# A change to a kernel

A Trainium2 kernel in Tile. Each change is traced through the code before it is run; then its result is given, and at the end why.

## The inputs

From the reference program:

~~~python
D_MODEL = 1024
BATCH = 1
SEQ = 1024
DEPTH = 1
D_RNN = D_MODEL
RNN_HEADS = 8
RNN_BLOCK = D_RNN // RNN_HEADS
RNN_CONV = 4
RG_C = 8.0
ATT_HEADS = 8
HEAD_DIM = 128
ATT_WIDTH = ATT_HEADS * HEAD_DIM
Q_BLOCK = 128
D_FF = 3 * D_MODEL
FFN_CONV = 3
EPS = 1e-6
IN_SPLITS = (D_RNN, D_RNN, ATT_WIDTH, ATT_WIDTH, ATT_WIDTH, D_MODEL, D_MODEL)
D_IN = sum(IN_SPLITS)
kernel_name = "hybrid_rglru_stickbreak_adaln_convffn"
_drawn_inputs = setup_inputs
def setup_inputs(seed: int = 0) -> dict:
    key = jax.random.key(seed)
    ks = jax.random.split(key, 24)
    n = jax.random.normal
    L, D = DEPTH, D_MODEL
    u = jax.random.uniform(ks[10], (L, D_RNN), minval=0.9, maxval=0.999)
    a0 = u ** (1.0 / RG_C)
    lam = jnp.log(a0) - jnp.log1p(-a0)
    return {
        "x": n(ks[0], (BATCH, SEQ, D), jnp.float32),
        "c": n(ks[1], (BATCH, D), jnp.float32),
        "ada_w": n(ks[2], (L, D, 6 * D), jnp.float32) * (0.5 * D ** -0.5),
        "ada_b": n(ks[3], (L, 6 * D), jnp.float32) * 0.01,
        "norm1_g": 1.0 + 0.05 * n(ks[4], (L, D), jnp.float32),
        "w_in": n(ks[5], (L, D, D_IN), jnp.float32) * D ** -0.5,
        "conv_w": n(ks[6], (L, RNN_CONV, D_RNN), jnp.float32) * RNN_CONV ** -0.5,
        "conv_b": n(ks[7], (L, D_RNN), jnp.float32) * 0.01,
        "rg_wa": n(ks[8], (L, RNN_HEADS, RNN_BLOCK, RNN_BLOCK), jnp.float32) * RNN_BLOCK ** -0.5,
        "rg_ba": n(ks[9], (L, D_RNN), jnp.float32) * 0.01,
        "rg_wx": n(ks[11], (L, RNN_HEADS, RNN_BLOCK, RNN_BLOCK), jnp.float32) * RNN_BLOCK ** -0.5,
        "rg_bx": n(ks[12], (L, D_RNN), jnp.float32) * 0.01,
        "rg_lambda": lam.astype(jnp.float32),
        "q_norm_g": 1.0 + 0.05 * n(ks[13], (L, HEAD_DIM), jnp.float32),
        "k_norm_g": 1.0 + 0.05 * n(ks[14], (L, HEAD_DIM), jnp.float32),
        "w_out": n(ks[15], (L, D, D), jnp.float32) * D ** -0.5,
        "norm2_g": 1.0 + 0.05 * n(ks[16], (L, D), jnp.float32),
        "ffn_up": n(ks[17], (L, D, 2 * D_FF), jnp.float32) * D ** -0.5,
        "ffn_conv_w": n(ks[18], (L, FFN_CONV, 2 * D_FF), jnp.float32) * FFN_CONV ** -0.5,
        "ffn_conv_b": n(ks[19], (L, 2 * D_FF), jnp.float32) * 0.01,
        "ffn_down": n(ks[20], (L, D_FF, D), jnp.float32) * D_FF ** -0.5,
    }
def setup_inputs(seed=0):
    import zlib
    import numpy as np
    out = dict(_drawn_inputs(seed))
    spreads = {}
    factors = {'ada_b': 2.856,
     'conv_b': 5.451,
     'rg_ba': 64.0,
     'rg_bx': 25.317,
     'q_norm_g': 8.0,
     'k_norm_g': 8.0,
     'ffn_conv_b': 8.0}
    for name, (base, spread) in spreads.items():
        noise = np.random.default_rng([zlib.crc32(name.encode()), seed]).standard_normal(out[name].shape)
        drawn = base * np.exp(spread * noise) if base else spread * noise
        out[name] = __import__('jax').numpy.asarray(drawn.astype(out[name].dtype))
    for name, factor in factors.items():
        out[name] = (out[name] * factor).astype(out[name].dtype)
    return out
~~~

## The kernel

This version passes the check below. Parts that the changes do not touch are left out, as marked.

~~~python
import math
from contextlib import ExitStack
import concourse.bass as bass
import concourse.tile as tile
from concourse import mybir
from concourse._compat import with_exitstack
from concourse.masks import make_identity
F32 = mybir.dt.float32
F32R = mybir.dt.float32r
I32 = mybir.dt.int32
BF16 = mybir.dt.bfloat16
AF = mybir.ActivationFunctionType
ALU = mybir.AluOpType
P = 128
S = 1024
D = 1024
NB = D // P
H2 = 512
HEADS = 8
DFF = 3072
NF = DFF // P
NK = NF // 2
EPS = 1e-6
RG_C = 8.0
COLS = [("g1", 8), ("cb", 8), ("ba", 8), ("bx", 8), ("lam", 8), ("g2", 8), ("gq", 1), ("gk", 1), ("cw", 32),
        ("ab", 48), ("fb", 48), ("fw", 144)]
BUFS = {"raw": 2, "wh": 4, "wl": 4, "pre": 4, "beta": 3, "sg": 4}
WHOLE = (5, 7)
AHEAD = 2000
@with_exitstack
def trunk(ctx, tc, x, x_t, c, cols, ada_t, w_in, rg_w, w_out, ffn_up, ffn_down, out):
    nc = tc.nc
    out = out[0]
    mm = nc.tensor.matmul
    act = nc.scalar.activation
    tt = nc.vector.tensor_tensor
    stt = nc.vector.scalar_tensor_tensor
    tsc = nc.vector.tensor_scalar
    cst = ctx.enter_context(tc.tile_pool(name="cst", bufs=1))
    A = ctx.enter_context(tc.tile_pool(name="A", bufs=32))
    B = ctx.enter_context(tc.tile_pool(name="B", bufs=8))
    W = ctx.enter_context(tc.tile_pool(name="W", bufs=2))
    def atile(name):
        return A.tile([P, H2], F32R, tag="a", name=name)
    def btile(name):
        return B.tile([P, S], F32, tag="b", name=name)
    def lo_of(out_, full, hi_):
        return tt(out=out_, in0=full, in1=hi_.bitcast(F32), op=ALU.subtract)
    ident = cst.tile([P, P], F32, name="ident")
    make_identity(nc, ident)
    sel = W.tile([P, 4, P], F32, tag="raw", name="sel").rearrange("p k m -> p (k m)")[:, :256].rearrange("p (a b) -> p a b", a=16)
# ... lines 52 to 54 left out
    selr = cst.tile([P, 16, 16], F32R, name="selr")
    nc.vector.tensor_copy(selr, sel)
    par = cst.tile([P, sum(k for _, k in COLS)], F32, name="par")
    nc.sync.dma_start(par, cols)
    mod = cst.tile([P, 48], F32, name="mod")
# ... lines 60 to 63 left out
    def col(name, j=0, k=1):
        return par[:, first[name] + j:first[name] + j + k]
    one = ExitStack()
    pp = one.enter_context(tc.tile_pool(name="m1p", bufs=1, space=bass.MemoryType.PSUM))
    cb = one.enter_context(tc.tile_pool(name="cb", bufs=1)).tile([P, D], F32, name="cb")
    gqs = cst.tile([P, 1], F32, name="gqs")
    def rsqrt(pool, src, p, n, scale, name):
        size = max(n, P) if pool is m1 else n
        m, r, t = (pool.tile([P, size], F32, tag=f"rs_{k}", name=f"{name}{k}", bufs=1)[:p, :n] for k in "mrt")
        y = pool.tile([P, size], I32, tag="rs_y", name=name + "y", bufs=1)[:p, :n]
        tsc(out=m, in0=src, scalar1=scale, scalar2=EPS, op0=ALU.mult, op1=ALU.add)
        tsc(out=y, in0=m.bitcast(I32), scalar1=1, scalar2=None, op0=ALU.logical_shift_right)
        tsc(out=y, in0=y, scalar1=-1.0, scalar2=float(0x5F3759DF), op0=ALU.mult, op1=ALU.add)
        cur = y.bitcast(F32)
        for _ in range(3):
            stt(out=t, in0=cur, scalar=-0.5, in1=cur, op0=ALU.mult, op1=ALU.mult)
            tt(out=t, in0=t, in1=m, op=ALU.mult)
            stt(out=r, in0=t, scalar=1.5, in1=cur, op0=ALU.add, op1=ALU.mult)
            cur = r
        return r
    hi = [[None, None] for _ in range(NB)]
    lo = [[None, None] for _ in range(NB)]
    s1 = cst.tile([P, NB], F32, name="s1")
    s2 = cst.tile([P, NB], F32, name="s2")
    sp8 = cst.tile([P, NB], F32, name="sp8")
    nsp8 = cst.tile([P, NB], F32, name="nsp8")
    m1 = one.enter_context(tc.tile_pool(name="m1", bufs=1))
    def wsplit(w, j, n, name, ahead=AHEAD, lo_eng=None):
        kk = 4 // n
        parts = []
        with tc.high_priority(offset=ahead):
            for i in range(NB // kk):
                raw = W.tile([P, kk, n * P], F32, tag="raw", name=f"{name}r{i}", bufs=2)
                for b in range(n):
                    nc.sync.dma_start(raw[:, :, b * P:(b + 1) * P], w[j + b, :, kk * i:kk * i + kk, :])
                wh = W.tile([P, kk, n * P], F32R, tag="wh", name=f"{name}h{i}", bufs=4)
                wl = W.tile([P, kk, n * P], F32R, tag="wl", name=f"{name}l{i}", bufs=4)
                nc.scalar.copy(wh, raw)
                (lo_eng or nc.vector).tensor_tensor(out=wl, in0=raw, in1=wh.bitcast(F32), op=ALU.subtract)
                parts.append((wh, wl))
        return parts
    def dot(t, n):
        stt(out=t, in0=t, scalar=1.0, in1=cb, op0=ALU.mult, op1=ALU.mult, accum_out=mod[:, n:n + 1])
    def modulate(t, n):
        dot(t, n)
        tt(out=mod[:, n:n + 1], in0=mod[:, n:n + 1], in1=col("ab", n), op=ALU.add)
    def halves(t, hf):
        return t[:, hf * H2:(hf + 1) * H2]
    def gemm(acc, parts, hi, lo, hfs, ks=range(NB)):
        for k in ks:
            wh, wl = parts[k // 4]
            for i, (w, r) in enumerate(((wh, hi), (wh, lo), (wl, hi))):
                for hf in hfs:
                    mm(acc[hf], w[:, k % 4], r[k][hf], start=(k == 0 and i == 0), stop=(k == NB - 1 and i == 2))
    ab1 = cst.tile([P, NB], F32, name="ab1")
    nc.vector.tensor_scalar_add(ab1, col("ab", 8, 8), 1.0)
    ada_rows = ada_t.rearrange("(n p) k -> n p k", p=P)
    def load_modulation(j):
        if j % 4 < 2:
            both = m1.tile([P, 2, D], F32, tag=("vh", "vl")[j % 4], name=f"ada{j}")
            sc, sh = both[:, 0], both[:, 1]
        else:
            sc, sh = (m1.tile([P, D], F32, tag=tag, name=f"ada{n}", bufs=2) for tag, n in (("al", 8 + j), ("ah", j)))
        nc.sync.dma_start(sc, ada_rows[8 + j])
        nc.sync.dma_start(sh, ada_rows[j])
        return sc, sh
    def scale_shift(j, sc, sh):
        dot(sc, 8 + j)
        dot(sh, j)
        stt(out=s1[:, j:j + 1], in0=mod[:, 8 + j:9 + j], scalar=ab1[:, j:j + 1], in1=col("g1", j),
            op0=ALU.add, op1=ALU.mult)
        tt(out=mod[:, j:j + 1], in0=mod[:, j:j + 1], in1=col("ab", j), op=ALU.add)
    def first_load(comp, rtag):
        raws = []
        for i in range(2):
            raw = (W if rtag == "raw" else m1).tile([P, 4, P], F32, tag=rtag, name=f"w{comp}_0r{i}", bufs=BUFS[rtag])
            nc.sync.dma_start(raw, w_in[comp * NB, :, 4 * i:4 * i + 4, :])
            raws.append(raw)
        return raws
    def first_split(comp, raws, htag, ltag):
        parts = []
        for i, raw in enumerate(raws):
            wh = (W if htag == "wh" else m1).tile([P, 4, P], F32R, tag=htag, name=f"w{comp}_0h{i}", bufs=BUFS[htag])
            wl = (W if ltag == "wl" else m1).tile([P, 4, P], F32R, tag=ltag, name=f"w{comp}_0l{i}", bufs=BUFS[ltag])
            nc.scalar.copy(wh, raw)
            parts.append((wh, wl))
        return parts
    def first_rest(comp, raws):
        for (wh, wl), raw in zip(first_w[comp], raws):
            lo_of(wl, raw, wh)
    ss = cst.tile([P, NB], F32, name="ss")
    FIRST = ((3, "acc"), (2, "z"), (6, "tp"))
    with tc.manual_schedule():
# ... lines 157 to 168 left out
        def squares(t):
            junk = m1.tile([P, D], F32, tag="y", name=f"junk1_{t}", bufs=2)
            act(junk, xr[t], AF.Square, accum_out=ss[:, t:t + 1])
        def weights(comp, htag, ltag):
            first_w[comp] = first_split(comp, raws[comp], htag, ltag)
            first_rest(comp, raws[comp])
        def norm(on_act):
            r = rsqrt(m1, ss, P, NB, 1.0 / D, "r1")
            for t in range(NB):
                if t in on_act:
                    act(xr[t], xr[t], AF.Identity, scale=r[:, t:t + 1])
                else:
                    tsc(out=xr[t], in0=xr[t], scalar1=r[:, t:t + 1], scalar2=None, op0=ALU.mult)
        def channels(n):
            j, hf = units[n]
            px = pp.tile([P, H2], F32, tag=("st", "py")[n % 2], name=f"px{j}_{hf}", bufs=1)
            for u in range(4):
                nc.tensor.transpose(px[:, u * P:(u + 1) * P], xr[4 * hf + u][:, j * P:(j + 1) * P], ident)
            hi[j][hf] = atile(f"hh{j}_{hf}")
            hn[n] = m1.tile([P, H2], F32, tag="prr", name=f"hn{j}_{hf}", bufs=4)
            for dst in (hi[j][hf], hn[n]):
                act(dst, px, AF.Identity, bias=mod[:, j:j + 1], scale=s1[:, j:j + 1])
        def rest(n):
            j, hf = units[n]
            lo[j][hf] = atile(f"hl{j}_{hf}")
            lo_of(lo[j][hf], hn.pop(n), hi[j][hf])
        units = [(j, hf) for j in range(NB) for hf in range(2)]
        first_acc = {comp: [pp.tile([P, H2], F32, tag=tag, name=f"acc{comp}_0_{hf}", bufs=2) for hf in range(2)]
# ... lines 197 to 207 left out
        for hf in range(2):
# ... lines 209 to 211 left out
        for n, (j, hf) in enumerate(units):
# ... lines 213 to 222 left out
    tu = cst.tile([P, NB], F32, name="tu")
    ts_ = cst.tile([P, NB], F32, name="ts_")
    tz = cst.tile([P, NB], F32, name="tz")
    act(tu, lam, AF.Abs)
    act(tu, tu, AF.Exp, scale=-1.0)
    nc.vector.tensor_scalar_add(ts_, tu, 2.0)
    nc.vector.reciprocal(ts_, ts_)
    tt(out=ts_, in0=ts_, in1=tu, op=ALU.mult)
    tt(out=tz, in0=ts_, in1=ts_, op=ALU.mult)
    nc.vector.memset(tu, 1.0 / 17)
    for m in (15, 13, 11, 9, 7, 5, 3, 1):
        tt(out=tu, in0=tu, in1=tz, op=ALU.mult)
        nc.vector.tensor_scalar_add(tu, tu, 1.0 / m)
    tt(out=tu, in0=tu, in1=ts_, op=ALU.mult)
    tsc(out=tz, in0=lam, scalar1=-1.0, scalar2=0.0, op0=ALU.mult, op1=ALU.max)
# ... lines 238 to 241 left out
    mix = []
    dram = ctx.enter_context(tc.tile_pool(name="dr", bufs=1, space=bass.MemoryType.DRAM))
    ybd = dram.tile([HEADS, P, S], F32, name="ybd")
    gts = dram.tile([2, D], F32, name="gts")
    rkd = dram.tile([HEADS, S], F32, name="rkd")
    x2d = dram.tile([NB, P, D], F32, name="x2d")
    yed = dram.tile([NF, P, S], F32, name="yed")
    td = dram.tile([NF, P, S], F32, name="td")
    wsd = dram.tile([8, NK, P, H2], F32, name="wsd")
    def proj(comp, h, evac):
        parts = wsplit(w_in, comp * NB + h, 1, f"w{comp}_{h}") if h or comp not in first_acc else None
        for hf in range(2):
            if parts:
                acc = pp.tile([P, H2], F32, tag="acc", name=f"acc{comp}_{h}_{hf}", bufs=2)
                gemm({hf: acc}, parts, hi, lo, (hf,))
            else:
                acc = first_acc[comp][hf]
            with tc.high_priority(offset=AHEAD):
                evac(hf, acc)
    def pre(name):
        return m1.tile([P, H2], F32, tag="pre", name=name, bufs=4)
    def prr(name):
        return m1.tile([P, H2], F32R, tag="prr", name=name, bufs=4)
    def squares(st, base, hf, acc, nm):
        sh, sq, sl_ = prr(f"sh{nm}"), pre(f"sq{nm}"), prr(f"sl{nm}")
        act(sh, acc, AF.Square)
        act(sq, acc, AF.Square)
        lo_of(sl_, sq, sh)
        for s_ in (sh, sl_):
            for t in range(4):
                row = base + 4 * hf + t
                mm(st, selr[:, row], s_[:, t * P:(t + 1) * P], start=(row == 0 and s_ is sh),
                   stop=(row == 15 and s_ is sl_))
    def qk(h):
        st = pp.tile([P, H2], F32, tag="st", name=f"st{h}", bufs=1)[:16, :P]
        kg = [None, None]
        def evac_k(hf, acc):
            kg[hf] = pre(f"kg{h}_{hf}")
            act(kg[hf], acc, AF.Identity, scale=col("gk"))
            squares(st, 0, hf, acc, f"k{h}_{hf}")
        qh = B.tile([P, S], F32R, tag="b", name=f"qh{h}")
        ql = B.tile([P, S], F32R, tag="b", name=f"ql{h}")
        def evac_q(hf, acc):
            act(halves(qh, hf), acc, AF.Identity, scale=gqs)
            stt(out=halves(ql, hf), in0=acc, scalar=gqs, in1=halves(qh, hf).bitcast(F32),
                op0=ALU.mult, op1=ALU.subtract)
            squares(st, 8, hf, acc, f"q{h}_{hf}")
        proj(3, h, evac_k)
        proj(2, h, evac_q)
        with tc.high_priority(offset=AHEAD):
            r16 = rsqrt(m1, st, 16, P, 1.0 / P, f"r{h}")
            ptr = pp.tile([P, H2], F32, tag="st", name=f"rt{h}", bufs=1)[:, :16]
            nc.tensor.transpose(ptr, r16, ident[:16, :16])
            rkq = m1.tile([P, 24], F32, tag="rkq", name=f"rkq{h}", bufs=2)
# ... lines 296 to 298 left out
            kh = B.tile([P, S], F32R, tag="b", name=f"kh{h}")
            kl = B.tile([P, S], F32R, tag="b", name=f"kl{h}")
            for hf in range(2):
                rb = m1.tile([P, H2], F32, tag="prr", name=f"rb{h}_{hf}", bufs=4)
# ... lines 303 to 307 left out
    def values(h):
        parts = wsplit(w_in, 4 * NB + h, 2, f"wv{h}")
        vh = m1.tile([P, NB, 2 * P], F32R, tag="vh", name=f"vh{h}")
        vl = m1.tile([P, NB, 2 * P], F32R, tag="vl", name=f"vl{h}")
        for tq in range(4):
            hf = tq // 2
            acc = pp.tile([P, H2], F32, tag="acc", name=f"accv{h}_{tq}", bufs=2)
# ... lines 315 to 328 left out
    def attention(h, y, qh, ql, kh, kl, rkq, vt):
        vh, vl = vt
        d0 = (h % 2) * P
        for g in range(NB // 2):
            nslab = (2 * g + 5) // 4
            ah = [m1.tile([P, 4, 2, P], F32R, tag="ah", name=f"ah{h}_{g}_{i}", bufs=2) for i in range(nslab)]
            al = [m1.tile([P, 4, 2, P], F32R, tag="al", name=f"al{h}_{g}_{i}", bufs=2) for i in range(nslab)]
            for e in range(2):
# ... lines 337 to 340 left out
                for i in range((qb + 4) // 4 - 1, -1, -1):
# ... lines 342 to 344 left out
                    z = pp.tile([P, H2], F32, tag="z", name=f"z{h}_{qb}_{i}", bufs=2)
# ... lines 346 to 348 left out
                    beta = m1.tile([P, H2], F32, tag="beta", name=f"beta{h}_{qb}_{i}", bufs=3)
                    st = m1.tile([P, H2 + 1], F32, tag="st", name=f"stk{h}_{qb}_{i}", bufs=3)
# ... lines 351 to 367 left out
                    tp = pp.tile([P, H2], F32, tag="tp", name=f"tp{h}_{qb}_{i}", bufs=2)
# ... lines 369 to 373 left out
            ada = m1.tile([P, D], F32, tag="ada", name=f"ada{h}_{g}")
            nc.sync.dma_start(ada, ada_rows[16 + 4 * h + g])
            with tc.issue_after(last_tt.ins):
                modulate(ada, 16 + 4 * h + g)
                down_sums(4 * h + g)
            py = pp.tile([P, H2], F32, tag="py", name=f"py{h}_{g}", bufs=1)
            nkb = 2 * g + 2
            for kb in range(nkb):
                e0 = 1 if kb == 2 * g + 1 else 0
                for i, (vv, aa) in enumerate(((vh, ah), (vh, al), (vl, ah))):
                    mm(py[:, e0 * P:2 * P], vv[:, kb, d0:d0 + P], aa[kb // 4][:, kb % 4, e0:2],
                       start=(kb == 0 and i == 0), stop=(kb == nkb - 1 and i == 2))
            nc.scalar.copy(y[:, 2 * g * P:(2 * g + 2) * P], py[:, :2 * P])
    wds = {}
    def down_sums(slot):
        for q in range(48 * slot // 32, 48 * (slot + 1) // 32):
            k, i = divmod(q, 4)
            if i == 0:
                wds[k] = [m1.tile([P, H2], F32, tag="wd", name=f"wd{k}_{n}", bufs=4) for n in range(4)]
                for t, (kh_, nf) in zip(wds[k], ((0, 0), (0, 1), (1, 1), (1, 0))):
                    r0 = (kh_ * NK + k) * P
                    nc.sync.dma_start(t, ffn_down[r0:r0 + P, nf * H2:(nf + 1) * H2])
            b = wds[k]
            n, dst, a, op, c_ = ((7, 2, 1, ALU.subtract, 2), (5, 1, 0, ALU.subtract, 1), (6, 0, 2, ALU.subtract, 0),
                                 (4, 3, 3, ALU.add, 0))[i]
            tt(out=b[dst], in0=b[a], in1=b[c_], op=op)
            nc.sync.dma_start(wsd[n, k], b[dst])
    def gate_b(h):
        sg = []
        def evac_g(hf, acc):
            g = m1.tile([P, H2], F32, tag="sg", name=f"sg{h}_{hf}", bufs=4)
            act(g, acc, AF.Sigmoid)
            sg.append(g)
        proj(6, h, evac_g)
        return sg
    def gate_row(i):
        n = (16, 40)[i]
        ptr = pp.tile([P, H2], F32, tag="st", name=f"gt{i}p", bufs=1)[:NB, :P]
        nc.tensor.transpose(ptr, mod[:, n:n + 8], ident)
        row = m1.tile([P, P], F32, tag="rs_m", name=f"gt{i}r")[:NB]
        nc.vector.tensor_copy(row, ptr)
        nc.sync.dma_start(gts[i].rearrange("(t p) -> t p", p=P), row)
    for h in range(HEADS):
        y = m1.tile([P, S], F32, tag="y", name=f"yb{h}", bufs=2)
# ... lines 418 to 427 left out
        for hf in range(2):
# ... lines 429 to 437 left out
    fps = banks.enter_context(tc.tile_pool(name="fps", bufs=2, space=bass.MemoryType.PSUM))
    def acc_tile(name):
        return fps.tile([P, S], F32, tag="acc", name=name, bufs=3)
    m3 = ctx.enter_context(tc.tile_pool(name="m3", bufs=2, side="right"))
    wo = [[None, None] for _ in range(NB)]
    with ExitStack() as both:
        wo1 = both.enter_context(tc.tile_pool(name="wo1", bufs=1))
        def wo_rows(k, tags=None):
            h_, l_ = [], []
            for hf in range(2):
                raw = W.tile([P, H2], F32, tag="raw", name=f"wor{k}_{hf}", bufs=2)
                nc.sync.dma_start(raw, w_out[k * P:(k + 1) * P, hf * H2:(hf + 1) * H2])
                for lst, nm in ((h_, "h"), (l_, "l")):
                    if tags:
                        tag, n = tags[len(h_) + len(l_)]
                        lst.append(m2.tile([P, H2], F32R, tag=tag, name=f"wo{nm}{k}_{hf}", bufs=n))
                    else:
                        lst.append(wo1.tile([P, H2], F32R, tag=f"wo{nm}{k}_{hf}", name=f"wo{nm}{k}_{hf}"))
                nc.scalar.copy(h_[hf], raw)
                lo_of(l_[hf], raw, h_[hf])
            wo[k] = (h_, l_)
        m2 = both.enter_context(tc.tile_pool(name="m2", bufs=2))
        def proj2(comp, h):
            parts = wsplit(w_in, comp * NB + h, 1, f"w{comp}_{h}")
            acc = acc_tile(f"acc{comp}_{h}")
            gemm([halves(acc, 0), halves(acc, 1)], parts, hi, lo, (0, 1))
            return acc
        def t2(tag, h, hf, dt=F32, bufs=2):
            return m2.tile([P, H2], dt, tag=tag, name=f"{tag}{h}_{hf}", bufs=bufs)
        order = [None]
        def act_next(*args, **kw):
            with tc.issue_after(order[0]) if order[0] is not None else ExitStack():
                order[0] = act(*args, **kw).ins
        def lru_head(h):
            acc = proj2(0, h)
            raw = m2.tile([P, 2, P], F32, tag="rg", name=f"rg{h}")
            nc.sync.dma_start(raw, rg_w[h])
            gh = m2.tile([P, 2, P], F32R, tag="rgh", name=f"rgh{h}")
            gl = m2.tile([P, 2, P], F32R, tag="rgl", name=f"rgl{h}")
# ... lines 477 to 490 left out
            for hf in range(2):
# ... lines 492 to 494 left out
                for i, (b, nm, lst) in enumerate((("ba", "r", rs), ("bx", "i", is_))):
                    pg = fps.tile([P, H2], F32, tag="px", name=f"pg{h}_{hf}_{b}", bufs=2)
# ... lines 497 to 526 left out
        def gate(comp, h, func):
            acc = proj2(comp, h)
            gs = []
            for hf in range(2):
                gs.append(t2(f"gate{comp}", h, hf))
                with tc.high_priority(offset=AHEAD):
                    act_next(gs[hf], halves(acc, hf), func)
            return gs
        gt1 = wo1.tile([P, D], F32, name="gt1", bufs=1)
        nc.sync.dma_start(gt1, gts[0:1].broadcast_to((P, D)))
        for h in range(HEADS):
            mix.append(btile(f"mix{h}"))
            nc.sync.dma_start(mix[h], ybd[h])
            head = lru_head(h)
            gelu = gate(1, h, AF.Gelu_apprx_tanh)
            hs = lru_tail(h, *head)
            ga = gate(5, h, AF.Sigmoid) if h >= len(early_ga) else [halves(early_ga[h], hf) for hf in range(2)]
            for g in (gelu, ga):
                for hf in range(2):
                    tt(out=hs[hf], in0=hs[hf], in1=g[hf], op=ALU.mult)
            for hf in range(2):
                tt(out=halves(mix[h], hf), in0=halves(mix[h], hf), in1=hs[hf], op=ALU.add)
            if 2 <= h < 6:
                wo_rows(h - 2)
        mh = [[None, None] for _ in range(NB)]
        ml = [[None, None] for _ in range(NB)]
        for hf in range(2):
            for k in range(NB):
                mh[k][hf] = atile(f"mh{k}_{hf}")
                ml[k][hf] = atile(f"ml{k}_{hf}")
                nc.scalar.copy(mh[k][hf], halves(mix[k], hf))
                lo_of(ml[k][hf], halves(mix[k], hf), mh[k][hf])
                if hf == 0 and k < 4:
                    wo_rows(4 + k, [(("xh", 1), ("xl", 1), ("xc", 2), ("xc", 2)), (("r", 2), ("r", 2), ("th", 2), ("th", 2)),
                                    (("i", 2), ("i", 2), ("aa", 2), ("aa", 2)),
                                    (("gate1", 2), ("gate1", 2), ("gate5", 2), ("gate5", 2))][k])
        x2 = []
        def out_block(t):
            hf, ts_ = t // 4, slice((t % 4) * P, (t % 4 + 1) * P)
            xt = btile(f"x2_{t}")
            nc.sync.dma_start(xt, x[t * P:(t + 1) * P, :])
            acc = acc_tile(f"ao{t}")
            for k in range(NB):
                wh, wl = wo[k]
                for i, (m, w) in enumerate(((mh, wh), (mh, wl), (ml, wh))):
                    for nf in range(2):
                        mm(halves(acc, nf), m[k][hf][:, ts_], w[nf],
                           start=(k == 0 and i == 0), stop=(k == NB - 1 and i == 2))
            for nf in range(2):
                og = m2.tile([P, H2], F32, tag="hs", name=f"og{t}_{nf}")
                tt(out=og, in0=halves(acc, nf), in1=halves(gt1, nf), op=ALU.mult)
                tt(out=halves(xt, nf), in0=og, in1=halves(xt, nf), op=ALU.add)
            x2.append(xt)
            nc.sync.dma_start(x2d[t], xt)
            junk = m2.tile([P, D], BF16, tag="hs", name=f"junk2_{t}")
            ss = m3.tile([P, 1], F32, tag="ss", name=f"ss2_{t}")
            act(junk, xt, AF.Square, accum_out=ss)
            r2 = rsqrt(m3, ss, P, 1, 1.0 / D, f"r2_{t}")
            act(xt, xt, AF.Identity, scale=r2)
        def bank_tile(name):
            return halves(acc_tile(name), 0)
        def normed(hf, j, dsts):
            px = fps.tile([P, H2], F32, tag="px", name=f"px2{hf}_{j}", bufs=2)
            for u in range(4):
                nc.tensor.transpose(px[:, u * P:(u + 1) * P], x2[4 * hf + u][:, j * P:(j + 1) * P], ident)
            for dst in dsts:
                act(dst, px, AF.Identity, bias=mod[:, 24 + j:25 + j], scale=s2[:, j:j + 1])
        Bm = {n: ([None] * 4, [None] * 4) for n in range(1, 8)}
        for t in range(4):
            out_block(t)
        for n, j0 in ((1, 0), (2, 4)):
            for i in range(4):
                h_, l_ = atile(f"b{n}h{i}"), atile(f"b{n}l{i}")
                hn = m3.tile([P, H2], F32, tag="hn", name=f"hn0_{j0 + i}", bufs=3)
# ... lines 601 to 603 left out
        def in_turn(tag, name, dt, n_w, n_f, count={}):
            n = count[tag] = count.get(tag, -1) + 1
            if n % (n_w + n_f) < n_w:
                return W.tile([P, H2], dt, tag=tag, name=name, bufs=n_w)
            return F.tile([P, H2], dt, tag=tag, name=name, bufs=n_f)
        def part_tiles(f, n):
            if n == 5:
                return [F.tile([P, H2], F32R, tag=f"x1{a}", name=f"u{a}{f}_5", bufs=2) for a in "hl"]
            return [in_turn(f"w{a}", f"u{a}{f}_{n}", F32R, 4, 1) for a in "hl"]
        def split(full, h_, l_):
            nc.scalar.copy(h_, full)
            lo_of(l_, full, h_)
        EARLY = 6
        ups, ys, cs, raw, banks_of = {}, {}, {}, {}, {}
        def piece(f, row, half):
            return ffn_up[f + NF * row, :, 4 * half:4 * half + 4, :]
        def blk(t):
            return t.rearrange("p (k m) -> p k m", k=4)
        def parts_of(f, n, key):
            h_, l_ = part_tiles(f, n)
            split(raw[f, key], h_, l_)
            ups[f, n] = h_, l_
        def early_load(f, n, t):
            raw[f, n] = t
            nc.sync.dma_start(blk(t), piece(f, 0, n - 1))
        def w_raw(name):
            return W.tile([P, H2], F32, tag="raw", name=name, bufs=2)
# ... lines 631 to 634 left out
        for t in range(4, NB):
            out_block(t)
    H = ctx.enter_context(tc.tile_pool(name="H", bufs=24, reuse_waits="tile"))
    F = ctx.enter_context(tc.tile_pool(name="F", bufs=1, reuse_waits="tile"))
    def htile(name, dt=F32R):
        return H.tile([P, H2], dt, tag="h", name=name)
    RAWS = {"R": 3, "Q": 2, "a": 1, "d": 2}
    def load(f, key, row, half):
        raw[f, key] = F.tile([P, H2], F32, tag=f"raw{key}", name=f"{key}{f}", bufs=RAWS[key])
        nc.sync.dma_start(blk(raw[f, key]), piece(f, row, half))
    def add(f, key, row, half):
        nc.gpsimd.dma_start(blk(raw[f, key]), piece(f, row, half), accum_op=ALU.add)
    def x1(f):
        parts_of(f, 5, "R")
        add(f, "R", 0, 0)
    def x2_(f):
        parts_of(f, 6, "R")
        add(f, "R", 0, 1)
    def x3(f):
        parts_of(f, 7, "Q")
    def x4(f):
        parts_of(f, 3, "R")
    def a11(f):
        parts_of(f, 1, "Q")
        add(f, "Q", 1, 0)
    def a12(f):
        parts_of(f, 2, "a")
    def a22(f):
        parts_of(f, 4, "d")
    def load_r(f):
        load(f, "R", 1, 0)
        add(f, "R", 1, 1)
    def load_q(f):
        load(f, "Q", 0, 0)
        if f < EARLY:
            add(f, "Q", 1, 0)
    def load_a(f):
        if f >= EARLY:
            load(f, "a", 0, 1)
    def load_d(f):
        load(f, "d", 1, 1)
    def product(bank, f, n, first, last):
        w = ups.pop((f, n))
        for k in range(4):
            ks = slice(k * P, (k + 1) * P)
            for i, (a, b) in enumerate(((0, 0), (0, 1), (1, 0))):
                mm(bank, w[a][:, ks], Bm[n][b][k], start=(first and k == 0 and i == 0),
                   stop=(last and k == 3 and i == 2), skip_group_check=True)
    def early(f, n):
        if n == 1:
            banks_of[f] = bank_tile(f"e{f}"), F.tile([P, S], F32, tag="es", name=f"es{f}", bufs=3)
        bank, es = banks_of[f]
        product(bank, f, n, n == 1, n == 2)
        nc.scalar.copy(halves(es, 2 - n), bank)
        if n == 2:
            nc.sync.dma_start(yed[f], es)
# ... lines 691 to 693 left out
        def taps(i, d):
            j, y = ((f, ys[f][0]), (NF + f, ys[f][1]))[i]
            if d == 0:
                cs[f, i] = btile(f"c{j}")
                act(cs[f, i], y, AF.Identity, bias=col("fb", j), scale=col("fw", 2 * 48 + j))
            else:
                stt(out=cs[f, i][:, d:], in0=y[:, :S - d], scalar=col("fw", (2 - d) * 48 + j), in1=cs[f, i][:, d:],
                    op0=ALU.mult, op1=ALU.add)
        def gate():
            act(cs[f, 0], cs[f, 0], AF.Gelu_apprx_tanh)
        def finish():
            tt(out=cs[f, 0], in0=cs[f, 0], in1=cs[f, 1], op=ALU.mult)
            nc.sync.dma_start(td[f], cs[f, 0])
        return [[lambda: taps(0, 0), lambda: taps(0, 1)], [lambda: taps(0, 2), lambda: taps(1, 0)],
                [lambda: taps(1, 1)], [gate, lambda: taps(1, 2)], [finish]]
    def load_yg(f):
        if f < EARLY:
            begun_early[f] = btile(f"yg{f}")
            nc.sync.dma_start(begun_early[f], yed[f])
    def begin(f):
        if f >= NF:
            return
        bx = bank_tile(f"bx{f}")
        if f < EARLY:
            yg = begun_early.pop(f)
            product(bx, f, 6, True, False)
            yv = F.tile([P, S], F32, tag="es", name=f"yv{f}", bufs=3)
# ... lines 721 to 726 left out
    def up(f, extra={}):
        is_early = f < EARLY
        bx, yg, yv = begun.pop(f)
# ... lines 730 to 733 left out
        by = bank_tile(f"by{f}")
# ... lines 735 to 743 left out
        else:
# ... lines 745 to 752 left out
            conv_ = dict(enumerate(conv_, 1))
        def total(dst, bank):
            if is_early:
                tt(out=dst, in0=bank, in1=p1, op=ALU.add)
            else:
                nc.scalar.copy(dst, bank)
        for slot, n in enumerate(order, 1):
# ... lines 760 to 763 left out
            elif n == 2:
                bz = fps.tile([P, H2], F32, tag="px", name=f"bz{f}", bufs=2)
# ... lines 766 to 794 left out
    t4s = [F.tile([P, H2], F32, tag="raw", name=f"t4_{i}", bufs=4) for i in range(4)]
    def keep(n, i, full, tile_):
        Bm[n][0][i], Bm[n][1][i] = tile_(f"b{n}h{i}"), tile_(f"b{n}l{i}")
        split(full, Bm[n][0][i], Bm[n][1][i])
    with tc.high_priority(offset=AHEAD):
        def early_raw(q, key):
            t = F.tile([P, H2], F32, tag=f"raw{key}", name=f"e{q}", bufs=RAWS[key]) if key else w_raw(f"e{q}")
            early_load(*turns[q], t)
# ... lines 803 to 811 left out
    def second_half(i):
        normed(1, i, (b12[i],))
        normed(1, 4 + i, (b22[i],))
        t3[i] = m3.tile([P, H2], F32, tag="hn", name=f"t3_{i}", bufs=3)
        tt(out=t3[i], in0=b12[i], in1=b22[i], op=ALU.subtract)
        plus_parts(t2s[i], t3[i], 1, i, ALU.subtract)
        stt(out=b12[i], in0=t2s[i], scalar=-1.0, in1=b22[i], op0=ALU.mult, op1=ALU.subtract)
    def plus_parts(dst, src, n, i, op):
        for part in Bm[n]:
            tt(out=dst, in0=src, in1=part[i].bitcast(F32), op=op)
            src = dst
    def t4(i):
        plus_parts(t4s[i], t2s[i], 2, i, ALU.add)
    def early_part(q):
        if q < 2 * EARLY:
            f, n = turns[q]
            parts_of(f, n, n)
            if q == 6:
                early_load(*turns[11], F.tile([P, H2], F32, tag="rawa", name="e11", bufs=RAWS["a"]))
# ... lines 831 to 842 left out
    with tc.manual_schedule():
        for s_ in range(2 * EARLY + 1):
# ... lines 845 to 855 left out
        ORDER = (1, 2, 7, 6, 5, 3, 4)
# ... lines 857 to 859 left out
        at = [0, 0]
        gt2 = [F.tile([P, H2], F32, tag=f"x1{a}", name=f"gt2{a}", bufs=2) for a in "hl"]
        for hf in range(2):
            nc.sync.dma_start(gt2[hf], halves(gts[1:2], hf).broadcast_to((P, H2)))
        def act_block(k, kh_, hf):
            return td[kh_ * NK + k][:, hf * H2:(hf + 1) * H2]
        def own(name, count=[0]):
            tag, bufs = (("rawR", 3), ("rawQ", 2), ("rawd", 2))[count[0] % 3]
            count[0] += 1
            return F.tile([P, H2], F32, tag=tag, name=name, bufs=bufs)
        def down_load(s_, side):
            n, k = steps[s_]
            if side:
# ... lines 873 to 891 left out
            draws[s_, side] = t
        def down_part(s_, side):
            n, k = steps[s_]
            dparts[s_, side] = atile(f"d{side}h{s_}"), atile(f"d{side}l{s_}")
            t = draws.pop((s_, side))
            split(t, *dparts[s_, side])
            if not side and n in (1, 7, 6):
                nc.gpsimd.dma_start(t, act_block(k, n != 1, n != 6), accum_op=ALU.add)
        def prepare(n):
            for _ in range(n):
                if at[1] == len(todo):
                    return
                while at[0] < min(at[1] + 8, len(todo)):
                    down_load(*todo[at[0]])
                    at[0] += 1
                down_part(*todo[at[1]])
                at[1] += 1
# ... lines 909 to 911 left out
        fps = ctx.enter_context(tc.tile_pool(name="dps", bufs=4, space=bass.MemoryType.PSUM, reuse_waits="tile"))
        later = [do for step in conv_steps(NF - 1) for do in step]
        def banks4(at, name):
            return [fps.tile([P, H2], F32, tag=f"d{b}", name=f"{name}{t}", bufs=1) for t, b in enumerate(at)]
        def x2_half(t, nf):
            xt = halves(btile(f"x3_{t}_{nf}"), 0)
            nc.sync.dma_start(xt, x2d[t][:, nf * H2:(nf + 1) * H2])
            return xt
        def store(t, nf, src):
            nc.sync.dma_start(out[t * P:(t + 1) * P, nf * H2:(nf + 1) * H2], src)
        def gated(blocks, mul=True, keep_=False):
            xts = {}
            def fetch(t, nf):
                xts[t, nf] = x2_half(t, nf)
            gate_ = [lambda b=b: tt(out=b[2], in0=b[2], in1=gt2[b[1]], op=ALU.mult) for b in blocks]
            return ([lambda b=b: fetch(*b[:2]) for b in blocks] + (gate_ if mul else []) +
                    [lambda b=b: tt(out=b[2], in0=b[2], in1=xts[b[:2]], op=ALU.add) for b in blocks] +
                    ([] if keep_ else [lambda b=b: store(*b) for b in blocks]))
        p1s, us, vs = ([htile(f"{n}s{t}", F32) for t in range(4)] for n in ("p1", "u", "v"))
        for b in range(8):
            fps.tile([P, H2], F32, tag=f"d{b}", name=f"d{b}", bufs=1)
        bx_, by_ = banks4((6, 7, 2, 3), "dx"), {}
        def closed(n, t):
# ... lines 935 to 953 left out
            elif n == 4:
                tt(out=us[t], in0=by_[4][t], in1=us[t], op=ALU.add)
                store(4 + t, 0, us[t])
        def down_step(s_, t):
            n, k = steps[s_]
            bank = (by_[n] if n in by_ else bx_)[t]
            for i, (a, w) in enumerate(((0, 0), (0, 1), (1, 0))):
                mm(bank, dparts[s_, 0][a][:, t * P:(t + 1) * P], dparts[s_, 1][w],
                   start=(n in (1, 2, 7, 4) and k == 0 and i == 0), stop=(n in (2, 7, 3, 4) and k == NK - 1 and i == 2),
                   skip_group_check=True)
            if k == NK - 1:
                closed(n, t)
        LAST = 4
        for s_, (n, k) in enumerate(steps):
# ... lines 968 to 982 left out
    def blocks(w):
        return w.reshape(NB, P, -1, P).transpose(2, 1, 0, 3)
# ... lines 985 to 1001 left out
def kernel(**inputs):
# ... lines 1003 to 1006 left out
    for name, a in lay_out(inputs).items():
        arrays[f"in_{name}_dram"] = a
        args.append(nc.dram_tensor(f"in_{name}_dram", a.shape, mybir.dt.from_np(a.dtype), kind="ExternalInput").ap())
    args.append(nc.dram_tensor("out_0_dram", (1, S, D), F32, kind="ExternalOutput").ap())
# ... lines 1011 to 1015 left out
~~~

## The check

Each version is built for the chip and then run in the instruction-level simulator with its race detector on. The run must end, and the outputs must be finite and agree with the reference within bounds. A version can fail by a data race, a semaphore race, a deadlock, NaN or inf, wrong values, a read of memory that it has not written, or a refusal by the build. The simulator fills memory that was never written with NaN and refuses most reads of bytes that still belong to an earlier tile. Tile gives a tile its slot at its first write; tiles of one tag take their slots in the order in which the code first writes them, while other ready work may be reordered; a deadlock over slots is found when the kernel is built.

## Change 1, to the kernel above

~~~diff
--- before.py
+++ after.py
@@ -68,7 +68,7 @@
     cb = one.enter_context(tc.tile_pool(name="cb", bufs=1)).tile([P, D], F32, name="cb")
     gqs = cst.tile([P, 1], F32, name="gqs")
     def rsqrt(pool, src, p, n, scale, name):
-        size = max(n, P) if pool is m1 else n
+        size = max(n, P) if pool is m1 else 4
         m, r, t = (pool.tile([P, size], F32, tag=f"rs_{k}", name=f"{name}{k}", bufs=1)[:p, :n] for k in "mrt")
         y = pool.tile([P, size], I32, tag="rs_y", name=name + "y", bufs=1)[:p, :n]
         tsc(out=m, in0=src, scalar1=scale, scalar2=EPS, op0=ALU.mult, op1=ALU.add)
@@ -248,6 +248,7 @@
     yed = dram.tile([NF, P, S], F32, name="yed")
     td = dram.tile([NF, P, S], F32, name="td")
     wsd = dram.tile([8, NK, P, H2], F32, name="wsd")
+    osd = dram.tile([8, NB // 2, P, H2], F32, name="osd")
     def proj(comp, h, evac):
         parts = wsplit(w_in, comp * NB + h, 1, f"w{comp}_{h}") if h or comp not in first_acc else None
         for hf in range(2):
@@ -375,7 +376,7 @@
             nc.sync.dma_start(ada, ada_rows[16 + 4 * h + g])
             with tc.issue_after(last_tt.ins):
                 modulate(ada, 16 + 4 * h + g)
-                down_sums(4 * h + g)
+                weight_sums(4 * h + g)
             py = pp.tile([P, H2], F32, tag="py", name=f"py{h}_{g}", bufs=1)
             nkb = 2 * g + 2
             for kb in range(nkb):
@@ -385,19 +386,20 @@
                        start=(kb == 0 and i == 0), stop=(kb == nkb - 1 and i == 2))
             nc.scalar.copy(y[:, 2 * g * P:(2 * g + 2) * P], py[:, :2 * P])
     wds = {}
-    def down_sums(slot):
-        for q in range(48 * slot // 32, 48 * (slot + 1) // 32):
+    def weight_sums(slot):
+        for q in range(2 * slot, 2 * slot + 2):
             k, i = divmod(q, 4)
+            w, kept, kk, k0 = (ffn_down, wsd, NK, k) if k < NK else (w_out, osd, NB // 2, k - NK)
             if i == 0:
                 wds[k] = [m1.tile([P, H2], F32, tag="wd", name=f"wd{k}_{n}", bufs=4) for n in range(4)]
                 for t, (kh_, nf) in zip(wds[k], ((0, 0), (0, 1), (1, 1), (1, 0))):
-                    r0 = (kh_ * NK + k) * P
-                    nc.sync.dma_start(t, ffn_down[r0:r0 + P, nf * H2:(nf + 1) * H2])
+                    r0 = (kh_ * kk + k0) * P
+                    nc.sync.dma_start(t, w[r0:r0 + P, nf * H2:(nf + 1) * H2])
             b = wds[k]
             n, dst, a, op, c_ = ((7, 2, 1, ALU.subtract, 2), (5, 1, 0, ALU.subtract, 1), (6, 0, 2, ALU.subtract, 0),
                                  (4, 3, 3, ALU.add, 0))[i]
             tt(out=b[dst], in0=b[a], in1=b[c_], op=op)
-            nc.sync.dma_start(wsd[n, k], b[dst])
+            nc.sync.dma_start(kept[n, k0], b[dst])
     def gate_b(h):
         sg = []
         def evac_g(hf, acc):
@@ -439,23 +441,8 @@
     def acc_tile(name):
         return fps.tile([P, S], F32, tag="acc", name=name, bufs=3)
     m3 = ctx.enter_context(tc.tile_pool(name="m3", bufs=2, side="right"))
-    wo = [[None, None] for _ in range(NB)]
     with ExitStack() as both:
         wo1 = both.enter_context(tc.tile_pool(name="wo1", bufs=1))
-        def wo_rows(k, tags=None):
-            h_, l_ = [], []
-            for hf in range(2):
-                raw = W.tile([P, H2], F32, tag="raw", name=f"wor{k}_{hf}", bufs=2)
-                nc.sync.dma_start(raw, w_out[k * P:(k + 1) * P, hf * H2:(hf + 1) * H2])
-                for lst, nm in ((h_, "h"), (l_, "l")):
-                    if tags:
-                        tag, n = tags[len(h_) + len(l_)]
-                        lst.append(m2.tile([P, H2], F32R, tag=tag, name=f"wo{nm}{k}_{hf}", bufs=n))
-                    else:
-                        lst.append(wo1.tile([P, H2], F32R, tag=f"wo{nm}{k}_{hf}", name=f"wo{nm}{k}_{hf}"))
-                nc.scalar.copy(h_[hf], raw)
-                lo_of(l_[hf], raw, h_[hf])
-            wo[k] = (h_, l_)
         m2 = both.enter_context(tc.tile_pool(name="m2", bufs=2))
         def proj2(comp, h):
             parts = wsplit(w_in, comp * NB + h, 1, f"w{comp}_{h}")
@@ -532,8 +519,6 @@
                 with tc.high_priority(offset=AHEAD):
                     act_next(gs[hf], halves(acc, hf), func)
             return gs
-        gt1 = wo1.tile([P, D], F32, name="gt1", bufs=1)
-        nc.sync.dma_start(gt1, gts[0:1].broadcast_to((P, D)))
         for h in range(HEADS):
             mix.append(btile(f"mix{h}"))
             nc.sync.dma_start(mix[h], ybd[h])
@@ -546,43 +531,91 @@
                     tt(out=hs[hf], in0=hs[hf], in1=g[hf], op=ALU.mult)
             for hf in range(2):
                 tt(out=halves(mix[h], hf), in0=halves(mix[h], hf), in1=hs[hf], op=ALU.add)
-            if 2 <= h < 6:
-                wo_rows(h - 2)
-        mh = [[None, None] for _ in range(NB)]
-        ml = [[None, None] for _ in range(NB)]
-        for hf in range(2):
-            for k in range(NB):
-                mh[k][hf] = atile(f"mh{k}_{hf}")
-                ml[k][hf] = atile(f"ml{k}_{hf}")
-                nc.scalar.copy(mh[k][hf], halves(mix[k], hf))
-                lo_of(ml[k][hf], halves(mix[k], hf), mh[k][hf])
-                if hf == 0 and k < 4:
-                    wo_rows(4 + k, [(("xh", 1), ("xl", 1), ("xc", 2), ("xc", 2)), (("r", 2), ("r", 2), ("th", 2), ("th", 2)),
-                                    (("i", 2), ("i", 2), ("aa", 2), ("aa", 2)),
-                                    (("gate1", 2), ("gate1", 2), ("gate5", 2), ("gate5", 2))][k])
-        x2 = []
-        def out_block(t):
-            hf, ts_ = t // 4, slice((t % 4) * P, (t % 4 + 1) * P)
-            xt = btile(f"x2_{t}")
-            nc.sync.dma_start(xt, x[t * P:(t + 1) * P, :])
-            acc = acc_tile(f"ao{t}")
-            for k in range(NB):
-                wh, wl = wo[k]
-                for i, (m, w) in enumerate(((mh, wh), (mh, wl), (ml, wh))):
-                    for nf in range(2):
-                        mm(halves(acc, nf), m[k][hf][:, ts_], w[nf],
-                           start=(k == 0 and i == 0), stop=(k == NB - 1 and i == 2))
-            for nf in range(2):
-                og = m2.tile([P, H2], F32, tag="hs", name=f"og{t}_{nf}")
-                tt(out=og, in0=halves(acc, nf), in1=halves(gt1, nf), op=ALU.mult)
-                tt(out=halves(xt, nf), in0=og, in1=halves(xt, nf), op=ALU.add)
-            x2.append(xt)
-            nc.sync.dma_start(x2d[t], xt)
-            junk = m2.tile([P, D], BF16, tag="hs", name=f"junk2_{t}")
-            ss = m3.tile([P, 1], F32, tag="ss", name=f"ss2_{t}")
-            act(junk, xt, AF.Square, accum_out=ss)
-            r2 = rsqrt(m3, ss, P, 1, 1.0 / D, f"r2_{t}")
-            act(xt, xt, AF.Identity, scale=r2)
+        KO = NB // 2
+        gt1 = wo1.tile([P, D], F32, name="gt1", bufs=1)
+        nc.sync.dma_start(gt1, gts[0:1].broadcast_to((P, D)))
+        def keep_tile(tag, n, name):
+            return m2.tile([P, H2], F32, tag=tag, name=name, bufs=n)
+        p1s = [keep_tile(*a, f"p1s{t}") for t, a in enumerate((("xc", 2), ("xc", 2), ("xh", 1), ("xl", 1)))]
+        us = [keep_tile(tag, 2, f"us{t}") for t, tag in enumerate(("r", "r", "i", "i"))]
+        vs = [keep_tile(tag, 2, f"vs{t}") for t, tag in enumerate(("th", "th", "aa", "aa"))]
+        x2s = [keep_tile(tag, 2, f"x2s{t}") for t, tag in enumerate(("gate1", "gate1", "gate5", "gate5"))]
+        x1s = [W.tile([P, H2], F32, tag="wl", name=f"x1s{t}", bufs=4) for t in range(KO)]
+        x2, x2h, oparts = {}, {}, {}
+        def ptile(s_, name):
+            return wo1.tile([P, H2], F32R, tag="op", name=name, bufs=16) if s_ % 12 < 4 else atile(name)
+        def out_parts(s_, n, k):
+            left = {1: halves(mix[k], 0), 2: halves(mix[KO + k], 0), 4: halves(mix[KO + k], 1), 5: x1s[k], 6: x2s[k],
+                    3: x2s[k], 7: halves(mix[k], 1)}[n]
+            right = W.tile([P, H2], F32, tag="raw", name=f"or{n}_{k}", bufs=2)
+            if n < 4:
+                r0 = (k if n == 1 else KO + k) * P
+                nc.sync.dma_start(right, w_out[r0:r0 + P, n // 3 * H2:(n // 3 + 1) * H2])
+            else:
+                nc.sync.dma_start(right, osd[n, k])
+            oparts[s_] = []
+            for side, full in enumerate((left, right)):
+                h_, l_ = ptile(s_, f"o{side}h{s_}"), ptile(s_, f"o{side}l{s_}")
+                nc.scalar.copy(h_, full)
+                lo_of(l_, full, h_)
+                oparts[s_].append((h_, l_))
+        def out_mm(s_, n, k, t, bank):
+            (lh, ll), (rh, rl) = oparts[s_]
+            for i, (a, b) in enumerate(((lh, rh), (lh, rl), (ll, rh))):
+                mm(bank[t], a[:, t * P:(t + 1) * P], b, start=(n in (1, 2, 7) and k == 0 and i == 0),
+                   stop=(n in (2, 3, 4) and k == KO - 1 and i == 2), skip_group_check=True)
+        def product_out(n, bank, close):
+            for k in range(KO):
+                s_ = 4 * OUT.index(n) + k
+                out_parts(s_, n, k)
+                for t in range(4):
+                    out_mm(s_, n, k, t, bank)
+                    if k == KO - 1:
+                        with tc.high_priority(offset=AHEAD):
+                            close(t)
+        def gated_sum(t, nf, full, from_=None):
+            xin = W.tile([P, H2], F32, tag="wh", name=f"xi{t}_{nf}", bufs=4)
+            nc.sync.dma_start(xin, x[t * P:(t + 1) * P, nf * H2:(nf + 1) * H2])
+            tt(out=full, in0=full if from_ is None else from_, in1=halves(gt1, nf), op=ALU.mult)
+            def rest_():
+                tt(out=full, in0=full, in1=xin, op=ALU.add)
+                nc.sync.dma_start(x2d[t][:, nf * H2:(nf + 1) * H2], full)
+                junk = m2.tile([P, D], BF16, tag="hs", name=f"junk2_{t}_{nf}")
+                act(junk[:, :H2], full, AF.Square, accum_out=ss2[:, 2 * t + nf:2 * t + nf + 1])
+                x2h[t, nf] = full
+            return rest_
+        def over_norm(t0, n):
+            sums_ = m3.tile([P, 4], F32, tag="ssum", name=f"ssum{t0}")[:, :n]
+            both_ = ss2[:, 2 * t0:2 * (t0 + n)].rearrange("p (t f) -> p t f", f=2)
+            tt(out=sums_, in0=both_[:, :, 0], in1=both_[:, :, 1], op=ALU.add)
+            r2 = rsqrt(m3, sums_, P, n, 1.0 / D, f"r2_{t0}")
+            for t in range(t0, t0 + n):
+                x2[t] = btile(f"x2n{t}")
+                act(halves(x2[t], 0), x2h[t, 0], AF.Identity, scale=r2[:, t - t0:t - t0 + 1])
+                tsc(out=halves(x2[t], 1), in0=x2h[t, 1], scalar1=r2[:, t - t0:t - t0 + 1], scalar2=None, op0=ALU.mult)
+        OUT = (1, 2, 6, 5, 3, 7, 4)
+        ss2 = m3.tile([P, 2 * NB], F32, tag="ss2", name="ss2", bufs=1)
+        pair = [acc_tile(f"ox{i}") for i in range(2)]
+        bx = [halves(pair[t // 2], t % 2) for t in range(4)]
+        third = acc_tile("oz")
+        bz = [halves(third, 0), halves(third, 1)] + [fps.tile([P, H2], F32, tag="px", name=f"oz{t}", bufs=2) for t in range(2)]
+        product_out(1, bx, lambda t: nc.scalar.copy(p1s[t], bx[t]))
+        for k in range(KO):
+            tt(out=x1s[k], in0=halves(mix[k], 1), in1=halves(mix[KO + k], 1), op=ALU.add)
+            tt(out=x2s[k], in0=x1s[k], in1=halves(mix[k], 0), op=ALU.add)
+            tt(out=halves(mix[k], 1), in0=halves(mix[k], 1), in1=halves(mix[k], 0), op=ALU.add)
+        product_out(2, bz, lambda t: tt(out=p1s[t], in0=bz[t], in1=p1s[t], op=ALU.add))
+        product_out(6, bx, lambda t: nc.scalar.copy(us[t], bx[t]))
+        for t in range(4):
+            gated_sum(t, 0, p1s[t])()
+        for k in range(KO):
+            tt(out=x2s[k], in0=x2s[k], in1=halves(mix[KO + k], 0), op=ALU.add)
+        product_out(5, bx, lambda t: nc.scalar.copy(vs[t], bx[t]))
+        c12 = [W.tile([P, H2], F32, tag="wl", name=f"c12_{t}", bufs=4) for t in range(4)]
+        ends = {}
+        def close3(t):
+            ends[t] = gated_sum(t, 1, c12[t], bx[t])
+        product_out(3, bx, close3)
         def bank_tile(name):
             return halves(acc_tile(name), 0)
         def normed(hf, j, dsts):
@@ -592,8 +625,12 @@
             for dst in dsts:
                 act(dst, px, AF.Identity, bias=mod[:, 24 + j:25 + j], scale=s2[:, j:j + 1])
         Bm = {n: ([None] * 4, [None] * 4) for n in range(1, 8)}
-        for t in range(4):
-            out_block(t)
+        with tc.high_priority(offset=AHEAD):
+            for t in range(4):
+                ends.pop(t)()
+            over_norm(0, 4)
+        pair = [acc_tile(f"oy{i}") for i in range(2)]
+        by = [halves(pair[t // 2], t % 2) for t in range(4)]
         for n, j0 in ((1, 0), (2, 4)):
             for i in range(4):
                 h_, l_ = atile(f"b{n}h{i}"), atile(f"b{n}l{i}")
@@ -632,8 +669,18 @@
         for f, n in turns[:4]:
             early_load(f, n, w_raw(f"e{n}_{f}"))
             parts_of(f, n, n)
-        for t in range(4, NB):
-            out_block(t)
+        product_out(7, by, lambda t: tt(out=vs[t], in0=by[t], in1=vs[t], op=ALU.subtract))
+        for t in range(4):
+            gated_sum(4 + t, 1, vs[t])()
+        for k in range(KO):
+            out_parts(4 * OUT.index(4) + k, 4, k)
+        for t in range(4):
+            for k in range(KO):
+                out_mm(4 * OUT.index(4) + k, 4, k, t, by)
+            tt(out=us[t], in0=by[t], in1=us[t], op=ALU.subtract)
+            gated_sum(4 + t, 0, us[t])()
+            if t > 1:
+                over_norm(*((4, 3), (7, 1))[t - 2])
     H = ctx.enter_context(tc.tile_pool(name="H", bufs=24, reuse_waits="tile"))
     F = ctx.enter_context(tc.tile_pool(name="F", bufs=1, reuse_waits="tile"))
     def htile(name, dt=F32R):
~~~

### Trace

1. The hunks, in order.
 - `rsqrt` tiles outside `m1` become [P, 4].
 - A DRAM tile `osd` [8, 4, P, 512] is added.
 - `down_sums` becomes `weight_sums`, two steps per slot, with `w_out` for k = 12 to 15.
 - `wo`, `wo_rows`, `mh`/`ml` and `out_block` are removed, and `gt1` moves down.
 - Added: keep tiles in `m2` tags; `x1s`, `c12` (tag `wl`); `xi` (`wh`); `or` (`raw`); split parts in `op` (16 slots) or `atile` (tag `a`, 32); `x2n` in `btile` (tag `b`, 8); PSUM `ox`, `oz`, `oy` (acc, 3) and `oz0/1` (px).
 - The output projection becomes seven half-size products, in the order 1, 2, 6, 5, 3, 7, 4.
 - Products 7 and 4 stand after the block that writes the `b{n}h/l` tiles.

2. `rsqrt`: the callers in `m3` pass n = 4, 3 and 1, each sliced from 4 columns by `[:p, :n]`. The `m1` branch is unchanged. That closes on the slice.

3. `weight_sums`: slots 0 to 31 give q = 0 to 63.
 - q = 0 is k = 0, i = 0. q = 47 is k = 11, i = 3, the last of ffn_down. q = 48 gives k = 12, k0 = 0, kk = 4, rows 0 and 512 of w_out. q = 63 gives k0 = 3, rows 384 and 896.
 - Stored: n=7 is B12-B22, n=5 is B11-B12, n=6 is B12-B22-B11, n=4 is B21+B12-B22-B11.
 - `osd` indices reach [7, 3], inside [8, 4]. Every n that `out_parts` reads (4 to 7) is written under the same name.

4. Is the algebra right with its plus signs? Let A11 = mix[k] half 0, A12 = mix[4+k] half 0, A21 and A22 the second halves.
 - `x1s` = A21+A22, `x2s` = x1s+A11, later plus A12; mix[k] half 1 becomes A21+A11.
 - This is Winograd's form with the second row block negated, so the subtractions in the closes are expected.
 - C11 = P1+P2. `bx` holds P1, then P1+P6 (`us`), then plus P5 (`vs`), then plus P3 = C12.
 - C22 = by-vs with by = (A11+A21)(B12-B22). C21 = by-us after product 4 is added.
 - For n = 3 the right operand is rows 4+k, columns 512 onward, which is B22. The values agree.

5. PSUM: `ox0`, `ox1`, `oz` take six banks and px two, eight in all. Each bank[t] is one whole bank, so a start at k=0, i=0 clears only its own group's bits. Products 6, 5 and 3 have no start and add, as the Trainium skill's PSUM page describes for a matmul without `first_mm`. A synchronised read of an open group is allowed there. `oy0` and `oy1` follow in the acc rotation after close3 has read `bx`. No conflict appears.

6. The part tiles by `s_ % 12 < 4`: product 1 (s 0-3), product 5 (12-15) and product 4 (24-27) use `op`. Products 2, 6, 3 and 7 use `atile`: four tiles per step, sixteen per product. Code order in tag `a` near the end: product 3's sixteen, then the sixteen `b{n}h{i}`/`b{n}l{i}`, then product 7's sixteen (s 20-23, 20 % 12 = 8).

7. Tag `b`: who holds its eight slots when `over_norm(0, 4)` runs? The pool is `B` with `bufs=8`. `mix.append(btile(f"mix{h}"))` fills all eight. In the removed code `mh`/`ml` took the whole of mix before any `x2_` tile was written. Now the last reads of mix are:
 - mix[0..3]: half 1 is read by `out_parts` of product 7 (`7: halves(mix[k], 1)`).
 - mix[4..7]: half 1 is read by `out_parts` of product 4 (`4: halves(mix[KO + k], 1)`).
 Both calls stand after `over_norm(0, 4)`, whose `x2[t] = btile(f"x2n{t}")` needs four slots for t = 0 to 3.

8. Can later work run ahead and release mix? Ready work may be reordered, so the question is whether product 7's split can be issued before `x2n0..3` exist.
 - Its left part goes `h_, l_ = ptile(...)` to `atile`, then `nc.scalar.copy(h_, full)`, the first write of o0h20 in tag `a`.
 - Tiles of one tag are first written in code order, so the `b{n}h/l` tiles must be written first.
 - Those are allocated beside `hn0_`. Their filling lines, 601 to 603, are left out, but the printed names and `normed` (hf = 0) make them the normalised half-0 blocks. `normed` transposes `x2[4 * hf + u]` for u = 0 to 3, so all of `x2n0..3`.
 - Thus x2n0..3 wait for slots of mix, mix[0..3] wait for product 7's split, that waits for the b tiles, and those wait for x2n0..3.

9. Can product 4's split supply the four slots instead? It uses `op`, so tag `a` does not block it.
 - op order is o0h24, o0l24, o1h24, o1l24, o0h25 and so on. The first two need only mix[4] and slots freed by product 5, so mix[4] can be released.
 - o1h24 needs the tile or4_0 in W tag `raw`, two slots, after or7_0 to or7_3. or7_0 and or7_1 can load, but they are released only by product 7's split, which writes `a` tiles and is stuck. or7_2 therefore gets no slot, and neither does or4_0.
 - o0h25 comes after o1h24 in tag `op`, so mix[5] is never read by its split.
 - At most one slot is freed; x2n0 may be written, and x2n1 never. The cycle stands for every order.

10. Remaining places, briefly. `xi` for t = 4 to 7 uses W tag `wh`, whose four slots hold the split weights of `turns[:4]` (`in_turn` counts 0 to 3) until `early` multiplies them later, inside the manual schedule. Whether those matmuls can go ahead of `xi` rests on left-out lines, so this is a second suspicion of the same kind, not needed for the finding. The tag `wl` tiles: `x1s` is read by product 5 before `c12` is written in close3, and `c12` is read by over_norm before the u tiles need its slots. The `hs` junk tile is [P, D] BF16, 2 KiB, as before.

11. Each keep tile reuses a tag and a count that `wo_rows` had used with the same shape, and `op` at 16 × 2 KiB replaces 32 KiB of `wo` tiles in `wo1`, with `gt1` as before. No growth there suggests a refusal for space.

12. Weighing. Arithmetic, banks and indices hold. The slot cycle between tag `b` (mix against x2n) and tag `a` (b tiles before product 7's parts) is certain under the order rule for tags, and it is met when the kernel is built, before any value is computed. The forecast is a deadlock over slots.

Verdict before the run: it deadlocks (chance of passing: 4 in 100).

### Result

The version deadlocked.

~~~text
DeadlockException: Deadlock detected!
Tile x2n1_9405 (needed by I-9407, InstTensorScalarPtr from kernel.py::595) is waiting for a slot of tag 'b' of pool 'B' (bufs=8); all of that tag's slots are held by mix0_6932, mix1_7136, mix2_7340, mix3_7544, mix5_8017, mix6_8286, mix7_8555, x2n0_9402.
Tile px20_2_9441 (needed by I-9442, InstMatmult from kernel.py::624) is waiting for a slot of tag 'px' of pool 'fps' (bufs=2); all of that tag's slots are held by px20_0_9419, px20_1_9430.
Tile ul1_1_9513 (needed by I-9515, InstTensorTensor from kernel.py::48) is waiting for a slot of tag 'wl' of pool 'W' (bufs=4); all of that tag's slots are held by c12_1_9265, c12_2_9266, c12_3_9267, ul0_1_9507.
Tile e2_1_9522 (needed by I-9523, InstDMACopy from kernel.py::665) is waiting for a slot of tag 'raw' of pool 'W' (bufs=2); all of that tag's slots are held by e1_1_9510, e2_0_9516.
If the tiles on a line above must be live at the same time, raise bufs= for their tag or give some of them another tag.
  line 1058, in kernel: with tile.TileContext(nc, schedule_with_timeline_sim=True) as tc:
~~~

## Trying a fix

Steps 7 to 9 found it: x2n1_9405 waits in tag 'b' behind seven mix tiles and x2n0_9402, only mix4 having gone. Packing A22 beside A21+A11 empties mix4 to mix7 beforehand. Step 10's likely second wait, `xi` for t = 4 to 7 in `wh`, moves to `hs`.

~~~diff
--- before.py
+++ after.py
@@ -546,5 +546,5 @@
             return wo1.tile([P, H2], F32R, tag="op", name=name, bufs=16) if s_ % 12 < 4 else atile(name)
         def out_parts(s_, n, k):
-            left = {1: halves(mix[k], 0), 2: halves(mix[KO + k], 0), 4: halves(mix[KO + k], 1), 5: x1s[k], 6: x2s[k],
+            left = {1: halves(mix[k], 0), 2: halves(mix[KO + k], 0), 4: halves(mix[k], 0), 5: x1s[k], 6: x2s[k],
                     3: x2s[k], 7: halves(mix[k], 1)}[n]
             right = W.tile([P, H2], F32, tag="raw", name=f"or{n}_{k}", bufs=2)
@@ -575,5 +575,8 @@
                             close(t)
         def gated_sum(t, nf, full, from_=None):
-            xin = W.tile([P, H2], F32, tag="wh", name=f"xi{t}_{nf}", bufs=4)
+            if t < KO:
+                xin = W.tile([P, H2], F32, tag="wh", name=f"xi{t}_{nf}", bufs=4)
+            else:
+                xin = keep_tile("hs", 2, f"xi{t}_{nf}")
             nc.sync.dma_start(xin, x[t * P:(t + 1) * P, nf * H2:(nf + 1) * H2])
             tt(out=full, in0=full if from_ is None else from_, in1=halves(gt1, nf), op=ALU.mult)
@@ -605,4 +608,5 @@
             tt(out=x2s[k], in0=x1s[k], in1=halves(mix[k], 0), op=ALU.add)
             tt(out=halves(mix[k], 1), in0=halves(mix[k], 1), in1=halves(mix[k], 0), op=ALU.add)
+            nc.vector.tensor_copy(halves(mix[k], 0), halves(mix[KO + k], 1))
         product_out(2, bz, lambda t: tt(out=p1s[t], in0=bz[t], in1=p1s[t], op=ALU.add))
         product_out(6, bx, lambda t: nc.scalar.copy(us[t], bx[t]))
~~~

The copy follows the last use of each mix[k] first half, so mix4 to mix7 are finished before `over_norm(0, 4)`. In `hs`, `xi` and the junk tile alternate over two slots of 2 KiB, so nothing there waits on the early products. The remaining risk is a fault hidden behind this one: a space total, a PSUM group, or a slot wait resting on left-out lines. Chance of passing: 70 in 100.

The patched version passed the check.

The run confirms the packing: the patched version passes, though it was not run on a chip. That cures the fault and keeps all seven half-size products, at the price of four Vector copies that wait for product 1's splits. The `xi` hunk rested on left-out lines, as the try's "likely" admits. No run tested it alone, so it is not proven to be needed.

## Why change 1 failed

The deciding rule stands under The check: tiles of one tag are first written in code order, so a split that comes later in tag `a` cannot run ahead to release mix. Before the change, the code split all of mix into `mh` and `ml` ahead of the first `x2_` tile. The message's px, wl and raw lines follow from the same wait, since all of them need the missing normalised rows first.

On a chip. The build stops while the instructions are being ordered, so no program exists and nothing reaches a chip.

The trace in hindsight. The forecast was right, and steps 7 to 9 decided it; step 9's "At most one slot is freed" matches the message.

Step 9 is false in "or7_0 and or7_1 can load": `raw` is held by e1_1 and e2_0 with e2_1 still waiting, and `early_load` for `turns[:4]` stands before product 7, so no or7 tile had a slot. Its conclusion stands, because or4_0 queues behind them all the same.

Step 10's "c12 is read by over_norm before the u tiles need its slots" holds for the order of the code, but in the failing run only c12_0 got that far: ul1_1 waits while c12_1 to c12_3 are held. Its `wh` doubt stays a suspicion: the patched version moves `xi` for t = 4 to 7 out of `wh`, and no printed run shows that wait.

Step 8 rested on left-out lines for the b tiles, and px20_0 to px20_2 in the message support that reading.

To carry over. When a change makes a tile's last read come later in the code, or another tile of its tag come earlier, list who holds each slot of that tag at the next tile's first write, and follow the blocked reads through the other tags' order, staging tags such as `raw` included.
